# A change to a kernel

A Trainium2 kernel in raw Bass. Each change is traced through the code before it is run; then its result is given, and at the end why.

## The inputs

From the reference program:

~~~python
D_MODEL = 1024
BATCH = 1
SEQ = 512
DEPTH = 1
HEAD_DIM = 64
LRU_WIDTH = D_MODEL // 2
LRU_BLOCKS = 8
LRU_BLOCK_DIM = LRU_WIDTH // LRU_BLOCKS
CONV_WIDTH = 4
LRU_C = 8.0
NSA_HEADS = D_MODEL // 128
NSA_KV_HEADS = 2
NSA_GROUP = NSA_HEADS // NSA_KV_HEADS
NSA_WIDTH = NSA_HEADS * HEAD_DIM
NSA_KV_WIDTH = NSA_KV_HEADS * HEAD_DIM
CMP_LEN = 32
CMP_STRIDE = 16
SLC_LEN = 64
N_SELECT = 16
WINDOW = 512
SLC_Q_CHUNK = 32
FOX_HEADS = D_MODEL // 128
FOX_WIDTH = FOX_HEADS * HEAD_DIM
Q_BLOCK = 128
D_MIX = LRU_WIDTH + NSA_WIDTH + FOX_WIDTH
IN_SPLITS = (LRU_WIDTH, LRU_WIDTH,
             NSA_WIDTH, NSA_KV_WIDTH, NSA_KV_WIDTH, NSA_KV_WIDTH, NSA_KV_WIDTH, NSA_KV_WIDTH, NSA_KV_WIDTH,
             3 * NSA_HEADS, NSA_WIDTH,
             FOX_WIDTH, FOX_WIDTH, FOX_WIDTH, FOX_HEADS, FOX_WIDTH)
D_IN = sum(IN_SPLITS)
IN_OFFSETS = tuple(int(o) for o in np.cumsum(IN_SPLITS)[:-1])
NORM_EPS = 1e-6
NEG_INF = -1e30
FORCE_SCORE = 1e9
def setup_inputs(seed: int = 0) -> dict:
    key = jax.random.key(seed)
    ks = jax.random.split(key, 22)
    f32 = jnp.float32
    def nrm(k, shape, scale):
        return jax.random.normal(k, shape, f32) * scale
    L = DEPTH
    a0 = jax.random.uniform(ks[10], (L, LRU_WIDTH), f32, 0.9, 0.999)
    return {
        'x': nrm(ks[0], (BATCH, SEQ, D_MODEL), 1.0),
        'norm_g': 1.0 + nrm(ks[1], (L, D_MODEL), 0.1),
        'w_in': nrm(ks[2], (L, D_MODEL, D_IN), D_MODEL ** -0.5),
        'w_out': nrm(ks[3], (L, D_MIX, D_MODEL), D_MIX ** -0.5),
        'conv_w': nrm(ks[4], (L, CONV_WIDTH, LRU_WIDTH), CONV_WIDTH ** -0.5),
        'conv_b': nrm(ks[5], (L, LRU_WIDTH), 0.02),
        'lru_wa': nrm(ks[6], (L, LRU_BLOCKS, LRU_BLOCK_DIM, LRU_BLOCK_DIM), LRU_BLOCK_DIM ** -0.5),
        'lru_ba': nrm(ks[7], (L, LRU_WIDTH), 0.1),
        'lru_wx': nrm(ks[8], (L, LRU_BLOCKS, LRU_BLOCK_DIM, LRU_BLOCK_DIM), LRU_BLOCK_DIM ** -0.5),
        'lru_bx': nrm(ks[9], (L, LRU_WIDTH), 0.1),
        'lru_lambda': jnp.log(a0) - jnp.log1p(-a0),
        'nsa_q_g': 1.0 + nrm(ks[11], (L, HEAD_DIM), 0.1),
        'nsa_k_g': 1.0 + nrm(ks[12], (L, 3, HEAD_DIM), 0.1),
        'cmp_pe_k': nrm(ks[13], (L, CMP_LEN, HEAD_DIM), 0.1),
        'cmp_pe_v': nrm(ks[14], (L, CMP_LEN, HEAD_DIM), 0.1),
        'cmp_wk': nrm(ks[15], (L, CMP_LEN, HEAD_DIM, HEAD_DIM), (CMP_LEN * HEAD_DIM) ** -0.5),
        'cmp_wv': nrm(ks[16], (L, CMP_LEN, HEAD_DIM, HEAD_DIM), (CMP_LEN * HEAD_DIM) ** -0.5),
        'nsa_gate_b': nrm(ks[17], (L, 3 * NSA_HEADS), 0.1),
        'fox_q_g': 1.0 + nrm(ks[18], (L, HEAD_DIM), 0.1),
        'fox_k_g': 1.0 + nrm(ks[19], (L, HEAD_DIM), 0.1),
        'fox_f_b': 2.0 + nrm(ks[20], (L, FOX_HEADS), 0.5),
    }
def setup_inputs(seed=0):
    import zlib
    import numpy as np
    out = dict(_drawn_inputs(seed))
    spreads = {}
    factors = {'conv_b': 3.551,
     'lru_ba': 8.0,
     'lru_bx': 8.0,
     'nsa_q_g': 8.0,
     'nsa_k_g': 8.0,
     'cmp_pe_k': 8.0,
     'cmp_pe_v': 3.499,
     'nsa_gate_b': 8.0,
     'fox_q_g': 5.491,
     'fox_k_g': 5.369}
    for name, (base, spread) in spreads.items():
        noise = np.random.default_rng([zlib.crc32(name.encode()), seed]).standard_normal(out[name].shape)
        drawn = base * np.exp(spread * noise) if base else spread * noise
        out[name] = jnp.asarray(drawn.astype(out[name].dtype))
    for name, factor in factors.items():
        out[name] = (out[name] * factor).astype(out[name].dtype)
    return out
~~~

## The kernel

This version passes the check below. Parts that the changes do not touch are left out, as marked.

~~~python
from contextlib import ExitStack
import numpy as np
import concourse.bass as bass
from concourse import mybir
F32 = mybir.dt.float32
F32R = mybir.dt.float32r
BF16 = mybir.dt.bfloat16
ACT = mybir.ActivationFunctionType
ALU = mybir.AluOpType
AX = mybir.AxisListType
P = 128
SEQ, D = 512, 1024
HD = 64
KT = D // P
NT = SEQ // P
LRU_T = 512 // P
HEADS = 8
# ... lines 18 to 27 left out
CHUNKS = ([("u", j) for j in range(4)] + [("kc", 0), ("vc", 0), ("ks", 0), ("kw", 0)]
# ... lines 29 to 31 left out
N_IN = len(CHUNKS)
N_STREAM = N_IN + ET
AT = {x: c for c, x in enumerate(CHUNKS)}
NSA_NORMED = 6
NORMED = [c for c, (kind, _) in enumerate(CHUNKS) if kind in ("ks", "kw", "nq", "fq", "fk")]
# ... lines 37 to 40 left out
NSA_END = AT["zl", 3] + 1
FOX_END = AT["zn", 3] + 1
RAW, HL = 3, 4
AHEAD = 3
T_LAG, V_LAG = 5, 7
# ... lines 46 to 51 left out
COLS = {"u": 0, "zl": 512, "nq": 1024, "kc": 1536, "vc": 1664, "ks": 1792, "vs": 1920, "kw": 2048, "vw": 2176,
        "gl": 2304, "zn": 2328, "fq": 2840, "fk": 3352, "vf": 3864, "fl": 4376, "zf": 4384}
CH = {}
_at = 0
for _n, _w in (("norm_g", KT), ("conv_w", CONV * LRU_T), ("conv_b", LRU_T), ("ba", LRU_T), ("bx", 2 * LRU_T),
# ... lines 57 to 60 left out
CH_W = _at
IDENT, BLOCK, CAUSAL, CMPMASK, CONST_W = 0, P, 2 * P, 3 * P, 3 * P + NT * CMP_PAD
FIRST_Z = AT["zn", 0]
TAIL_AT = {AT["ks", 0]: ((0, 0), (0, 1)), AT["vn", 0]: ((0, 2),), AT["fq", 0]: ((1, 2), (2, 0)), AT["fq", 1]: ((2, 1),),
           AT["vf", 0]: ((2, 2),), AT["vf", 2]: ((3, 0), (3, 1), (3, 2))}
# ... lines 66 to 75 stand in the diff
    ctx = ExitStack()
    with ctx:
        def sem(name):
            return ctx.enter_context(nc.semaphore(name))
        def sb(name, shape, dt=F32, where=ctx):
            return where.enter_context(nc.sbuf_tensor(name, shape, dt))
        raw = sb("raw", [P, RAW, D])
        sb("wh_gap", [P, 16])
        wh = sb("wh", [P, HL, D], F32R)
        wl = sb("wl", [P, HL, D], F32R)
        cst = sb("cst", [P, CONST_W])
        chn = sb("chn", [P, CH_W])
# ... lines 88 to 96 left out
        qr = sb("qr", [P, 2, SEQ])
# ... lines 98 to 109 left out
        with ExitStack() as w:
            parts_nsa = sb("parts_nsa", [P, 4, SEQ], F32R, w)
# ... lines 112 to 118 left out
        with ExitStack() as v:
            xh = sb("xh", [P, KT, SEQ], F32R, v)
            xl = sb("xl", [P, KT, SEQ], F32R, v)
            with ExitStack() as m:
# ... lines 123 to 126 left out
                with ExitStack() as w:
                    x_raw = sb("x_raw", [P, KT, SEQ], F32, w)
# ... lines 129 to 142 left out
                with ExitStack() as w:
# ... lines 144 to 146 left out
                    with ExitStack() as p:
                        parts_fox = sb("parts_fox", [P, 4, SEQ], F32R, p)
# ... lines 149 to 156 left out
        with ExitStack() as v:
            x_res = sb("x_res", [P, NT, D], F32, v)
            y_out = sb("y_out", [P, NT, D], F32, v)
# ... lines 160 to 165 left out
        PTB = len(PT)
        OUT = (bank[2], bank[3])
        x_loaded = [sem(f"x_loaded{i}") for i in range(X_PARTS)]
# ... lines 169 to 177 stand in the diff
        proj_done, proj_read = sem("proj_done"), sem("proj_read")
        pad_ready = sem("pad_ready")
        conv_first, conv_done = sem("conv_first"), sem("conv_done")
# ... lines 181 to 192 left out
        k_cmp_n, k_cmp_hr, k_cmp_ready = sem("k_cmp_n"), sem("k_cmp_hr"), sem("k_cmp_ready")
        v_cmp_T, v_cmp_ready = sem("v_cmp_T"), sem("v_cmp_ready")
        sq_ready, sq_high, sq_low = sem("sq_ready"), sem("sq_high"), sem("sq_low")
# ... lines 196 to 202 stand in the diff
        rcp_ready, p_scaled = sem("rcp_ready"), sem("p_scaled")
        pT_ready, pT_dve, pT_act = sem("pT_ready"), sem("pT_dve"), sem("pT_act")
        av_done, pair_done = sem("av_done"), sem("pair_done")
# ... lines 206 to 208 left out
        def chain(eng, name):
            s, n = sem(name), [0]
            def link(ins):
                n[0] += 1
                ins.then_inc(s, 1)
                eng().wait_ge(s, n[0])
# ... lines 215 to 217 left out
        def width(c):
            return KT * VN_P if c < N_IN and CHUNKS[c][0] == "vn" else D
        def proj_bank(unit):
            first = max(proj_units(c) for c in (0, NSA_END, FOX_END) if proj_units(c) <= unit)
            return PROJ[(unit - first) % len(PROJ)]
        def wait_bank(eng, unit):
            if unit >= len(PROJ):
                eng.wait_ge(proj_read, unit - len(PROJ) + 1)
        def ahead(c):
            early = {AT["nq", 1]: (AT["vn", 0], AT["vn", 1]), AT["nq", 2]: (AT["vn", 2],), AT["nq", 3]: ()}
            return early.get(c, (c + AHEAD,))
        def norm_bank(n):
# ... lines 230 to 239 stand in the diff
            return o_nsa[:, k + 1, :] if k < NT - 1 else y_lru[:, k - (NT - 1), :] if k < KT - 1 else sq[:, :]
        def wait_x(eng, k):
            eng.wait_ge(x_loaded[k * X_PARTS // KT], 16)
# ... lines 243 to 254 left out
        def query_and_ones(h):
            if h // 2 in Q_SLOT:
                return wl[:, Q_SLOT[h // 2] % HL, h % 2 * SEQ:(h % 2 + 1) * SEQ]
            return q_first[:, h % 2, :]
        def wait_slot(eng, c):
            k = c - HL
            if k >= N_IN:
                eng.wait_ge(w_used, k - N_IN + 1)
            elif k >= 0:
                eng.wait_ge(proj_done, proj_units(k + 1))
# ... lines 265 to 310 left out
        def wait_pT(eng, u):
            if copied_by_act(u):
                eng.wait_ge(pT_act, sum(copied_by_act(x) for x in range(u + 1)))
            else:
                eng.wait_ge(pT_dve, sum(not copied_by_act(x) for x in range(u + 1)))
        def wait_pT_buffer(eng, u):
            w = u // PAIR_UNITS
            if w >= 2:
                eng.wait_ge(av_done, NT * (w - 1))
# ... lines 320 to 335 left out
        def _(sp):
            def load_w(c):
                if c >= N_STREAM:
                    return
                if c >= RAW:
                    sp.wait_ge(wl_ready, c - RAW + 1)
                src = (w_in[c] if c < N_IN else w_out[c - N_IN])[:, 0:width(c)]
                sp.dma_start(raw[:, c % RAW, 0:width(c)], src).then_inc(raw_loaded[c % RAW], 16)
            def stack(c):
                kind, j = CHUNKS[c]
                sp.wait_ge(l_ready, nth_normed(c) + 1)
                if nth_normed(c) == NSA_NORMED:
                    sp.wait_ge(s_ready, NSA_UNITS)
                parts = norm_parts(c)
                for s in range(2):
# ... lines 351 to 371 stand in the diff
                elif i > 0:
                    sp.wait_ge(s_ready, NSA_UNITS + PAIR_UNITS)
                for s in range(2):
                    own, other = half_of(s), half_of(1 - s)
                    dst = query_and_ones(2 * i + s)
                    sp.dma_start(dst[own, :].bitcast(F32), q_fox[own, 2 * i + s, :].bitcast(F32)).then_inc(q_placed[i], 16)
                    if i in Q_SLOT:
                        sp.dma_start(dst[other, :].bitcast(F32), q_first[other, s, :].bitcast(F32)).then_inc(q_placed[i], 16)
            def place_zeros():
                sp.wait_ge(cmp_prod, 2)
                sp.wait_ge(fox_consts, 4)
                for s in range(2):
                    other = half_of(1 - s)
                    sp.dma_start(k_fox[other, s::2, 1, :].bitcast(F32),
                                 q_first[other, s:s + 1, :].bitcast(F32).broadcast_to([HD, HEADS // 2, SEQ])
                                 ).then_inc(zeros_placed, 16)
            def place_c(i):
                sp.wait_ge(c_ready, 1)
                sp.wait_ge(zeros_placed, 32)
                for h in (2 * i, 2 * i + 1):
                    sp.dma_start(k_fox[const_rows(h % 2), h, 1, :].bitcast(F32),
                                 c_rows[h:h + 65:32, :].bitcast(F32)).then_inc(c_placed[i], 16)
            def pair_up(i):
                sp.wait_ge(proj_read, proj_units(AT["kc" if i == 0 else "vc", 0]) + 1)
                for g in range(KVH):
                    half = slice(g * HD, (g + 1) * HD)
                    sp.dma_start(kv_pair[0:HD, i, g, :], kv_cm[half, i, :]).then_inc(kv_shifted[i], 16)
                    sp.dma_start(kv_pair[HD:P, i, g, 0:SEQ - 1], kv_cm[half, i, 1:SEQ]).then_inc(kv_shifted[i], 16)
# ... lines 400 to 408 stand in the diff
            load_w(3)
            sp.wait_ge(xl_ready, KT)
            sp.dma_start(lru_w_sb[:, :, :, :], lru_w).then_inc(lru_w_loaded, 16)
# ... lines 412 to 423 stand in the diff
                        pair_up(0 if CHUNKS[k][0] == "kc" else 1)
                k = c - STACK_LAG
                if k == AT["fq", 2]:
                    place_queries(0)
                if k in NORMED:
# ... lines 429 to 431 left out
                if c == N_IN + 4:
                    sp.wait_ge(proj_done, proj_units(N_IN))
                    sp.dma_start(x_res[:, :, :], x_tok).then_inc(res_loaded, 16)
            for n, t in enumerate(OUT_ORDER):
                for half in range(2):
                    cols = slice(half * 512, (half + 1) * 512)
                    sp.wait_ge(out_ready, 2 * n + half + 1)
                    sp.dma_start(out[t * P:(t + 1) * P, cols], y_out[:, t, cols]).then_inc(stored, 16)
            sp.wait_ge(stored, 16 * 2 * NT)
        @block.gpsimd
        def _(pool):
            nc.gpsimd.memset(v_blocks[:, :, :], 0.0).then_inc(zeros_ready, 1)
            nc.gpsimd.memset(eps1, EPS)
            nc.gpsimd.memset(half_eps[:, 0:1], -0.5 * EPS)
            nc.gpsimd.memset(half_eps[:, 1:2], -32 * EPS)
            nc.gpsimd.memset(eps64, 64 * EPS)
# ... lines 448 to 456 stand in the diff
                nc.gpsimd.memset(tile_sel[t * QUARTER:t * QUARTER + 1, t, :], 1.0).then_inc(sel_set, 1)
            pool.wait_ge(sel_set, NT + 1)
# ... lines 459 to 462 left out
            pool.wait_ge(chan_loaded, 16)
            for i, name in enumerate(("pe_k", "pe_v")):
                nc.gpsimd.tensor_copy(kv_pair[:, i, KVH, 0:CMP_LEN:2],
                                      chn[:, CH[name]:CH[name] + CMP_LEN // 2]).then_inc(pe_placed, 1)
            pool.wait_ge(xl_ready, KT)
            pool.wait_ge(x_sq, len(VECTOR_SQUARES))
            pool.wait_ge(x_sq_act, len(ACT_SQUARES))
            for j in range(LRU_T):
                nc.gpsimd.memset(u_pad[j][:, 0:CONV - 1], 0.0).then_inc(pad_ready, 1)
            def scale_probs(first, last):
                for u in range(first, last):
# ... lines 474 to 478 left out
                    nc.gpsimd.tensor_scalar(p, p, rcp[:, q % R_RING, u % 2:u % 2 + 1], gate,
                                            ALU.mult, ALU.mult).then_inc(p_scaled, 1)
# ... lines 481 to 484 left out
        def _(act):
# ... lines 486 to 489 left out
            def split(c):
                if c >= N_STREAM:
                    return
                act.wait_ge(raw_loaded[c % RAW], 16 * (c // RAW + 1))
                wait_slot(act, c)
                act.activation(wh[:, c % HL, 0:width(c)], raw[:, c % RAW, 0:width(c)], ACT.Copy).then_inc(wh_ready, 1)
# ... lines 496 to 504 left out
            def before(c):
# ... lines 506 to 512 left out
                if c in NORMED:
                    act.wait_ge(proj_read, proj_units(c) + 1)
                    n = nth_normed(c)
                    if n >= 1:
# ... lines 517 to 522 stand in the diff
                if j >= 2:
                    act.wait_ge(zl_done, 2 * j - 3)
                act.activation(zl_gated(j), y_lru[:, j, :], ACT.Sigmoid).then_inc(zl_sig, 1)
            def lru_sigmoids(j):
# ... lines 527 to 530 left out
                    for b in range(2):
                        own, other = half_of(b), half_of(1 - b)
                        act.activation(ig[j][own, :], gate_banks(j)[1][other, :], ACT.Sigmoid,
                                       bias=ch("bx", 2 * j + b)[other]).then_inc(lru_sig, 1)
# ... lines 535 to 537 left out
            def norm_seeds(c):
                kind = CHUNKS[c][0]
                if c in NORMED:
                    n = nth_normed(c)
                    act.wait_ge(norm_mean, n + 1)
                    eighth = kind in ("nq", "fq")
                    if n >= 1:
                        act.wait_ge(normed, n)
# ... lines 546 to 548 left out
                    act.activation(work[:, :], std[:, :], ACT.Square).then_inc(norm_seed, 1)
            def norm_high(c):
                kind, j = CHUNKS[c]
# ... lines 552 to 560 stand in the diff
                for j in js:
                    act.activation(lru_root(j), tau[j][:, :], ACT.Sqrt, scale=4.0).then_inc(lru_sqrt, 1)
                act.preload_act_table_set("natural_log_exp_and_others")
# ... lines 564 to 569 left out
            def cmp_move(i):
# ... lines 571 to 573 left out
                act.activation(cmp_late[:, :, :], half_windows(i)[HD:P], ACT.Copy).then_inc(cmp_moved, 1)
            def read_tokens(c, first, last):
# ... lines 576 to 578 left out
                for t in range(first, last):
# ... lines 580 to 596 left out
            def zeros_and_ones():
                act.wait_ge(cmp_prod, 2)
                for h in range(2):
                    other = half_of(1 - h)
                    act.activation(query_and_ones(h)[other, :], mask_row[other, 0:1].broadcast_to([HD, SEQ]),
                                   ACT.Copy).then_inc(fox_consts, 1)
                for h in range(2):
                    act.wait_ge(fox_consts, h + 1)
                    rows = const_rows(h)
                    act.activation(query_and_ones(h)[rows, :], one1[rows, :].broadcast_to([3, SEQ]),
                                   ACT.Copy).then_inc(fox_consts, 1)
            def place_log():
                act.wait_ge(log_T, 1)
                for t in range(NT):
                    act.activation(log_f[:, t * P:(t + 1) * P], PT[0][t * FG_W:t * FG_W + HEADS, 0:P],
                                   ACT.Copy).then_inc(log_placed, 1)
# ... lines 613 to 619 stand in the diff
            def z_gate(c):
                i = c - FIRST_Z
                act.wait_ge(proj_read, proj_units(c) + 1)
# ... lines 623 to 629 left out
            def older_high(i):
                for e in older_outputs(i):
                    dst, src = output_tile(e)
                    if e >= LRU_T:
                        act.wait_ge(y_ready, e - LRU_T + 1)
                    act.activation(dst(yh), src, ACT.Copy).then_inc(yh_ready, 1)
            def fox_high(i):
                act.wait_ge(y_ready, i + 1)
                act.activation(yh[:, LRU_T + i, :], z_raw(i), ACT.Copy).then_inc(yh_ready, 1)
# ... lines 639 to 651 left out
            def attention(first, last):
                for s, inside in steps(first, last):
                    u = inside(s - T_LAG)
                    if u is not None and copied_by_act(u):
                        act.wait_ge(pT_ready, u + 1)
                        wait_pT_buffer(act, u)
                        act.activation(pT_of(u), PT[u % PTB][:, 0:(unit(u)[3] + 1) * P], ACT.Copy).then_inc(pT_act, 1)
                    if inside(s) is not None:
                        unit_exp(s)
                    if s == 2 * PAIR_UNITS + T_LAG:
# ... lines 662 to 667 stand in the diff
            def high_x(k):
# ... lines 669 to 676 stand in the diff
            for k in ACT_SQUARES:
                act.activation(x_square(k), x_raw[:, k, :], ACT.Square).then_inc(x_sq_act, 1)
            split(2)
            lam = chn[:, CH["lam"]:CH["lam"] + LRU_T]
# ... lines 681 to 684 left out
            link(act.activation(rms, MEAN[:, 0:P], ACT.Ln, bias=eps1, scale=1.0 / D))
            link(act.activation(rms, rms, ACT.Exp, scale=-0.5))
            act.activation(rms_sq, rms, ACT.Square)
            act.activation(rms_w, MEAN[:, 0:P], ACT.Identity, bias=half_eps[:, 0:1],
                           scale=-0.5 / D).then_inc(rms_seed, 1)
            for c in range(NSA_END):
# ... lines 691 to 708 left out
                if c == AT["vn", 0]:
                    norm_seeds(c - 1)
                    act.wait_ge(k_cmp_n, 1)
                    for half in (slice(0, HD), slice(HD, P)):
                        act.activation(k_cmp_h[half], k_cmp[:, :, :], ACT.Copy).then_inc(k_cmp_hr, 1)
# ... lines 714 to 791 left out
        def _(dve):
# ... lines 793 to 795 left out
            def evac(c):
# ... lines 797 to 807 left out
                elif kind in ("zn", "zf"):
                    i = c - FIRST_Z
                    dst = z_raw(i)
                    if i == 0:
                        dve.wait_ge(l_ready, len(NORMED))
# ... lines 813 to 816 left out
                else:
                    n = nth_normed(c)
                    dst = qr[:, n % 2, :]
                    if n >= 2:
                        dve.wait_ge(l_ready, n - 1)
                dve.tensor_tensor(dst, proj_bank(unit)[:, :], rstd_bc[:, :], ALU.mult).then_inc(proj_read, 1)
# ... lines 823 to 837 left out
            def split_low(c):
                if c >= N_STREAM:
                    return
                dve.wait_ge(wh_ready, c + 1)
                cols = slice(0, width(c))
                dve.tensor_tensor(wl[:, c % HL, cols], raw[:, c % RAW, cols], wh[:, c % HL, cols].bitcast(F32),
                                  ALU.subtract).then_inc(wl_ready, 1)
            def zl_gate(j):
                dve.wait_ge(zl_sig, j + 1)
                dve.tensor_tensor(y_lru[:, j, :], y_lru[:, j, :], zl_gated(j), ALU.mult).then_inc(zl_done, 1)
            def lru_output(j):
                dve.wait_ge(zl_done, j + 1)
                dve.wait_ge(lru_h, j + 1)
                dve.tensor_tensor(y_lru[:, j, :], y_lru[:, j, :], lru_state(j), ALU.mult).then_inc(lru_out, 1)
            def norm_root(c):
                if c in NORMED:
                    n = nth_normed(c)
                    dve.wait_ge(norm_seed, n + 1)
                    scale = 64.0 if CHUNKS[c][0] in ("nq", "fq") else 1.0
                    link(dve.scalar_tensor_tensor(work[:, :], norm_bank(n), EPS, work[:, :], ALU.add, ALU.mult))
                    link(dve.scalar_tensor_tensor(std[:, :], work[:, :], -3.0 / scale, std[:, :], ALU.add, ALU.mult))
            def norm(c):
                if c in NORMED:
                    n = nth_normed(c)
                    dve.scalar_tensor_tensor(qr[:, n % 2, :], qr[:, n % 2, :], ch(GAIN[CHUNKS[c][0]]), std[:, :],
                                             ALU.mult, ALU.mult).then_inc(normed, 1)
            def low_parts(c):
                if c in NORMED:
# ... lines 866 to 872 stand in the diff
                    parts = norm_parts(c)
                    dve.wait_ge(sq_high, nth_normed(c) + 1)
                    dve.tensor_tensor(parts[:, 1, :], sq[:, :], parts[:, 0, :].bitcast(F32),
                                      ALU.subtract).then_inc(sq_low, 1)
            def gate_sums():
                dve.wait_ge(proj_read, proj_units(AT["vn", 2]))
                bias = chn[:, CH["fg_b"]:CH["fg_b"] + FG_W].unsqueeze(1).broadcast_to([P, NT, FG_W])
# ... lines 880 to 885 left out
            def log_sigmoid():
# ... lines 887 to 889 left out
                dve.tensor_tensor(gates[:, :, 0:HEADS], f, gates[:, :, 0:HEADS], ALU.subtract).then_inc(log_ready, 1)
            def forget_gates():
                one, b = std[96:96 + HEADS, :], work[0:HEADS, :]
                mid = std[0:HEADS, :].bitcast(F32R)
                dve.wait_ge(normed, len(NORMED))
# ... lines 895 to 903 left out
            def gate_input(j):
                dve.wait_ge(lru_sig, 3 * j + 3)
                dve.tensor_tensor(ig[j][:, :], ig[j][:, :], xc[j][:, :], ALU.mult).then_inc(lru_ix, 1)
            def scale_input(j):
                dve.wait_ge(lru_ix, j + 1)
                dve.wait_ge(lru_sqrt, j + 1)
                dve.tensor_tensor(ig[j][:, :], ig[j][:, :], lru_root(j), ALU.mult).then_inc(lru_ixs, 1)
            def lru_tail(j, part):
# ... lines 912 to 917 left out
                elif part == 1:
                    link(dve.scalar_tensor_tensor(g, g, -1.0, d, ALU.mult, ALU.mult))
                    dve.scalar_tensor_tensor(d, t, 1.0, d, ALU.subtract, ALU.mult).then_inc(lru_decay, 1)
                    dve.wait_ge(lru_decay, j + 1)
                else:
                    dve.tensor_tensor_scan(h, d, g, 0.0, ALU.mult, ALU.add).then_inc(lru_h, 1)
# ... lines 924 to 938 left out
            def cmp_transposed(t):
                dve.wait_ge(cmp_pT, t + 1)
                if t == 0:
                    dve.wait_ge(normed, 6)
# ... lines 943 to 945 left out
            def cmp_norm():
# ... lines 947 to 950 left out
                dve.scalar_tensor_tensor(kc, kc, ch("kcmp_g")[0:HD], ky, ALU.mult, ALU.mult).then_inc(k_cmp_n, 1)
            def cmp_low():
                dve.wait_ge(k_cmp_hr, 2)
                for half in (slice(0, HD), slice(HD, P)):
                    dve.tensor_tensor(k_cmp_l[half], k_cmp[:, :, :], k_cmp_h[0:HD].bitcast(F32),
                                      ALU.subtract).then_inc(k_cmp_ready, 1)
            def cmp_probs(t):
# ... lines 958 to 962 left out
                if t == 0:
                    dve.wait_ge(l_ready, 6)
# ... lines 965 to 970 left out
                dve.tensor_tensor(p3, p3, mx.unsqueeze(2).broadcast_to([P, HEADS, CMP_PAD]),
                                  ALU.subtract).then_inc(cmp_shift, 1)
# ... lines 973 to 987 left out
                dve.tensor_tensor(p3, p3, rc.unsqueeze(2).broadcast_to([P, HEADS, CMP_PAD]),
                                  ALU.mult).then_inc(cmp_p, 1)
# ... lines 990 to 1002 left out
            def z_times_o(c):
# ... lines 1004 to 1008 left out
                if i < 4:
                    dve.tensor_tensor(o_nsa[:, i, :], z, o_nsa[:, i, :], ALU.mult).then_inc(y_ready, 1)
                else:
                    dve.tensor_tensor(z, z, o_fox[:, i - 4, :], ALU.mult).then_inc(y_ready, 1)
            def older_low(i):
                for e in older_outputs(i):
                    dst, src = output_tile(e)
                    dve.wait_ge(yh_ready, split_outputs(e))
                    dve.tensor_tensor(dst(yl), src, dst(yh).bitcast(F32), ALU.subtract).then_inc(yl_ready, 1)
            def fox_low(i):
                dve.wait_ge(yh_ready, split_outputs(LRU_T + i))
                dve.tensor_tensor(yl[:, LRU_T + i, :], z_raw(i), yh[:, LRU_T + i, :].bitcast(F32),
                                  ALU.subtract).then_inc(yl_ready, 1)
# ... lines 1022 to 1033 left out
            def attention(first, last):
                for s, inside in steps(first, last):
# ... lines 1036 to 1045 left out
                    if first > 0 and s == last + 1:
                        z_times_o(FOX_END - 2)
                    if s == 1:
                        cmp_transposed(NT - 1)
                    u = inside(s - T_LAG)
# ... lines 1051 to 1056 left out
                    if u is not None and u % 2:
                        q = u // 2
                        dve.wait_ge(p_ready, u + 1)
                        if q >= R_RING:
                            dve.wait_ge(p_scaled, 2 * (q - R_RING) + 2)
                        dve.reciprocal(rcp[:, q % R_RING, :], rsum[:, q % R_RING, :]).then_inc(rcp_ready, 1)
                    if first == 0 and s == last + T_LAG:
                        split_low(NSA_END + 1)
                    if s == last + T_LAG:
                        split_low((NSA_END if first == 0 else FOX_END) - 1 + AHEAD)
                    if first == 0 and s == last + T_LAG:
                        lru_tail(1, 0)
                        lru_tail(1, 1)
                    v = values_step(first, last, s - 1)
                    if v is not None and NT - 1 in v[1]:
                        finish_pair(v[0])
            def low_x(k):
                dve.wait_ge(xh_ready, k + 1)
                dve.scalar_tensor_tensor(xl[:, k, :], x_raw[:, k, :], ch("norm_g", k), xh[:, k, :].bitcast(F32),
# ... lines 1076 to 1083 stand in the diff
            split_low(1)
            for k in VECTOR_SQUARES:
                dve.tensor_tensor(x_square(k), x_raw[:, k, :], x_raw[:, k, :], ALU.mult).then_inc(x_sq, 1)
            split_low(2)
            dve.wait_ge(lam_act, 1)
            lam = chn[:, CH["lam"]:CH["lam"] + LRU_T]
            link(dve.tensor_scalar(csp[:, 0, :], lam, -1.0, 0.0, ALU.mult, ALU.max))
            link(dve.tensor_tensor(csp[:, 0, :], csp[:, 0, :], csp[:, 1, :], ALU.add))
            dve.tensor_scalar(csp[:, 0, :], csp[:, 0, :], 4.0, None, ALU.mult).then_inc(csp_ready, 1)
            for first, n, scale in (("nq_g", 2, 64.0), ("ks_g", 3, 1.0)):
                g = chn[:, CH[first]:CH[first] + n]
                link(dve.tensor_scalar(g, g, -0.5 * scale, None, ALU.mult))
            dve.wait_ge(rms_seed, 1)
            link(dve.tensor_tensor(rms_w, rms_sq, rms_w, ALU.mult))
            dve.scalar_tensor_tensor(rms, rms_w, 1.5, rms, ALU.add, ALU.mult).then_inc(rms_ready, 1)
# ... lines 1099 to 1152 left out
            for c in range(NSA_END, FOX_END):
                before(c)
                norm_root(c - 1)
                if c == NSA_END:
# ... lines 1157 to 1159 left out
                if NSA_END < c < FOX_END - 2 and CHUNKS[c][0] != "zn":
                    split_low(c + AHEAD)
# ... lines 1162 to 1164 left out
                if c > NSA_END:
# ... lines 1166 to 1168 left out
                    lru_output(2)
                if c == AT["vf", 3]:
                    zl_gate(LRU_T - 1)
# ... lines 1172 to 1184 stand in the diff
                evac(c)
                z_times_o(c - 1)
                older_low(i)
                split_low(c + AHEAD)
                if i > 4:
                    fox_low(i - 1)
            z_times_o(N_IN - 1)
            fox_low(7)
            for e in range(ET):
                split_low(N_IN + e + AHEAD)
# ... lines 1195 to 1202 left out
        def _(pe):
            def project(c):
                kind, j = CHUNKS[c]
                slot = c % HL
                if kind in TOKEN_MAJOR:
# ... lines 1208 to 1210 left out
                    pe.wait_ge(wl_ready, c + n)
                    hi, lo = (w[:, slot:slot + n, 0:width(c)].rearrange("p s (k c) -> p k s c", k=KT) for w in (wh, wl))
# ... lines 1213 to 1236 left out
                pe.wait_ge(wl_ready, c + 1)
                for k in range(KT):
                    if k == KT // 2 and c == AT["kc", 0]:
                        gates_of(2)
                    if k == KT - 1 and c - 1 in NORMED:
# ... lines 1242 to 1244 left out
                    if k == KT // 2 - 1 and c == AT["zl", 1]:
                        cmp_transpose(0)
                    hi, lo = wh[:, slot, k * P:(k + 1) * P], wl[:, slot, k * P:(k + 1) * P]
                    pe.matmul(dst, hi, xh[:, k, :], start=(k == 0), stop=False)
                    pe.matmul(dst, hi, xl[:, k, :], start=False, stop=False)
                    mm = pe.matmul(dst, lo, xh[:, k, :], start=False, stop=(k == KT - 1))
# ... lines 1251 to 1268 stand in the diff
                mm.then_inc(proj_done, 1)
            def second_chunk(dst):
                hi, lo = ([w[:, 1, k * P:(k + 1) * P] for k in range(KT)] for w in (wh, wl))
                pe.wait_ge(wh_ready, 2)
                for k in range(3):
                    pe.matmul(dst, hi[k], xh[:, k, :], start=(k == 0), stop=False)
                    pe.matmul(dst, hi[k], xl[:, k, :], start=False, stop=False)
                pe.wait_ge(wl_ready, 2)
                for k in range(3):
                    pe.matmul(dst, lo[k], xh[:, k, :], start=False, stop=False)
                for k in range(3, KT):
                    if k == 4:
                        x_sums()
                    if k == KT - 1:
                        spread_rstd()
                    pe.matmul(dst, hi[k], xh[:, k, :], start=False, stop=False)
                    pe.matmul(dst, hi[k], xl[:, k, :], start=False, stop=False)
                    mm = pe.matmul(dst, lo[k], xh[:, k, :], start=False, stop=(k == KT - 1))
# ... lines 1287 to 1293 stand in the diff
                    for t in range(NT):
                        mm = pe.matmul(MEAN[t * QUARTER:(t + 1) * QUARTER, 0:P], ones[:, 0:QUARTER],
                                       x_square(k)[:, t * P:(t + 1) * P], start=(k == 0), stop=(k == KT - 1))
                mm.then_inc(x_sum, 1)
            def spread_rstd():
                pe.wait_ge(rms_ready, 1)
                pe.wait_ge(sel_set, NT + 1)
# ... lines 1301 to 1304 left out
            def head_mean(c):
                n = nth_normed(c)
                pe.wait_ge(sq_low, n + 1)
                if n >= 2:
                    pe.wait_ge(normed, n - 1)
                parts = norm_parts(c)
                pe.matmul(norm_bank(n), block_r[:, :], parts[:, 0, :], start=True, stop=False)
                pe.matmul(norm_bank(n), block_r[:, :], parts[:, 1, :], start=False, stop=True).then_inc(norm_mean, 1)
            def gates_of(j):
# ... lines 1314 to 1318 left out
                for i in range(2):
                    for b in range(2):
                        own, dst = half_of(b), half_of(b if i == 0 else 1 - b)
                        mm = pe.matmul(gate_banks(j)[i][dst, :], lru_w_sb[own, i, j, :], xc[j][own, :],
# ... lines 1323 to 1330 left out
                                   start=(j == 0), stop=(j == CMP_STRIDE // 2 - 1))
                mm.then_inc(cmp_prod, 1)
# ... lines 1333 to 1344 stand in the diff
                mm.then_inc(cmp_s, 1)
            def cmp_transpose(t):
# ... lines 1347 to 1351 left out
                for g in range(KVH):
                    mm = pe.transpose(PT[0][:, g * P:(g + 1) * P], qr[:, t % 2, g * P:(g + 1) * P], ident)
# ... lines 1354 to 1365 left out
            def unit_scores(u):
# ... lines 1367 to 1373 left out
                if u in (2, NSA_UNITS + 2):
                    pe.wait_ge(proj_read, proj_units(NSA_END if u == 2 else FOX_END) - 1)
                if u in (3, NSA_UNITS + 3):
                    pe.wait_ge(proj_read, proj_units(NSA_END if u == 3 else FOX_END))
# ... lines 1378 to 1425 left out
            pe.wait_ge(zeros_ready, 1)
# ... lines 1427 to 1457 left out
            for c in range(NSA_END, FOX_END):
                if c == NSA_END + 2:
                    wait_pT(pe, NSA_UNITS - 1)
                if c > NSA_END:
                    project(c)
                if c == AT["fk", 0]:
                    wait_pT(pe, NSA_UNITS - 2)
                    pe.wait_ge(log_ready, 1)
# ... lines 1466 to 1472 stand in the diff
                if c == FOX_END + 2:
                    wait_pT(pe, UNITS - 1)
                if c > FOX_END:
                    project(c)
            for e in range(ET):
                c = N_IN + e
                pe.wait_ge(wl_ready, c + 1)
                pe.wait_ge(yl_ready, split_outputs(e))
                for n, t in enumerate(OUT_ORDER):
                    if e == 0 and t == 1:
                        pe.wait_ge(pair_done, HEADS)
                    if e == 0 and t == 0:
                        pe.wait_ge(proj_read, proj_units(N_IN) - 1)
                    if e == 0 and t == 3:
                        pe.wait_ge(proj_read, proj_units(N_IN))
# ... lines 1488 to 1498 left out
def pack(x, norm_g, w_in, w_out, conv_w, conv_b, lru_wa, lru_ba, lru_wx, lru_bx, lru_lambda, nsa_q_g, nsa_k_g,
# ... lines 1500 to 1512 left out
    chan = np.zeros((P, CH_W), f)
# ... lines 1514 to 1563 left out
~~~

## The check

Each version is built for the chip and then run in the instruction-level simulator with its race detector on. The run must end, and the outputs must be finite and agree with the reference within bounds. A version can fail by a data race, a semaphore race, a deadlock, NaN or inf, wrong values, a read of memory that it has not written, or a refusal by the build. The simulator fills memory that was never written with NaN and refuses most reads of bytes that still belong to an earlier tile.

## Change 1, to the kernel above

~~~diff
--- before.py
+++ after.py
@@ -66,10 +66,11 @@
 OUT_ORDER = (2, 1, 0, 3)
 Q_SLOT = {1: N_IN - 2, 2: N_IN - 1}
 STACK_LAG = 6
-POOL_SQUARES, ACT_SQUARES, VECTOR_SQUARES = (0, 1), (2, 3, 4, 5), (6, 7)
-X_PARTS = KT // 2
+ACT_SQUARES, VECTOR_SQUARES = (0, 1, 2, 3, 4, 5), (6, 7)
+X_PARTS = KT
 QUARTER = P // NT
 WARM_UP = 12
+HALF = D // 2
 GATES_AT = {("u", 2): 0, ("u", 3): 1, ("kc", 0): 3}
 GAIN = {"ks": "ks_g", "kw": "kw_g", "nq": "nq_g", "fq": "fq_g", "fk": "fk_g"}
 def program(nc, xT, x_tok, w_in, w_out, chan, const, lru_w, cmp_w, out):
@@ -169,9 +170,10 @@
         const_loaded, chan_loaded = sem("const_loaded"), sem("chan_loaded")
         lru_w_loaded, cmp_w_loaded = sem("lru_w_loaded"), sem("cmp_w_loaded")
         raw_loaded = [sem(f"raw_loaded{i}") for i in range(RAW)]
+        half_loaded, wh_half, wl_half = sem("half_loaded"), sem("wh_half"), sem("wl_half")
         wh_ready, wl_ready, w_used = sem("wh_ready"), sem("wl_ready"), sem("w_used")
         xh_ready, xl_ready, x_sq = sem("xh_ready"), sem("xl_ready"), sem("x_sq")
-        x_sq_pool, x_sq_act, sel_set, zeros_ready = sem("x_sq_pool"), sem("x_sq_act"), sem("sel_set"), sem("zeros_ready")
+        x_sq_act, sel_set, zeros_ready = sem("x_sq_act"), sem("sel_set"), sem("zeros_ready")
         x_sum, rms_seed, rms_ready = sem("x_sum"), sem("rms_seed"), sem("rms_ready")
         rstd_spread, rcol_ready, rstd_ready = sem("rstd_spread"), sem("rcol_ready"), sem("rstd_ready")
         small_consts = sem("small_consts")
@@ -196,7 +198,7 @@
         norm_mean, norm_seed = sem("norm_mean"), sem("norm_seed")
         c_placed, zeros_placed = [sem(f"c_placed{i}") for i in range(HEADS // 2)], sem("zeros_placed")
         q_placed, fox_consts = [sem(f"q_placed{i}") for i in range(HEADS // 2)], sem("fox_consts")
-        normed, h_ready, l_ready, stacked = sem("normed"), sem("h_ready"), sem("l_ready"), sem("stacked")
+        normed, h_ready, l_ready, stacked = sem("normed"), sem("h_ready"), sem("l_ready"), [sem("stacked_even"), sem("stacked_odd")]
         cmp_s, cmp_shift, cmp_exp, cmp_p = sem("cmp_s"), sem("cmp_shift"), sem("cmp_exp"), sem("cmp_p")
         cmp_pT, cmp_pT_sb, cmp_o, cmp_o_read = sem("cmp_pT"), sem("cmp_pT_sb"), sem("cmp_o"), sem("cmp_o_read")
         s_ready, max_ready, p_ready = sem("s_ready"), sem("max_ready"), sem("p_ready")
@@ -230,10 +232,13 @@
             return (NORM_W if n % 2 else MEAN)[:, :]
         def nth_normed(c):
             return NORMED.index(c)
-        def stack_copies(c):
-            return 4 * c
+        COPIES = 4 * 16
+        def wait_stacked(eng, n):
+            eng.wait_ge(stacked[0], COPIES * ((n + 1) // 2))
+            eng.wait_ge(stacked[1], COPIES * (n // 2))
         def norm_parts(c):
-            return parts_nsa if nth_normed(c) < NSA_NORMED else parts_fox
+            n = nth_normed(c)
+            return (parts_nsa if n < NSA_NORMED else parts_fox)[:, 2 * (n % 2):2 * (n % 2) + 2, :]
         tile_sel = o_nsa[:, 0, :].rearrange("p (t q) -> p t q", t=NT)
         rms, rms_sq, rms_w = (work[:, i * P:(i + 1) * P] for i in range(3))
         def x_square(k):
@@ -351,21 +356,21 @@
                     own, other = half_of(s), half_of(1 - s)
                     if kind in ("nq", "fq"):
                         q = (q_nsa if kind == "nq" else q_fox)[:, 2 * j + s, :]
-                        copies = ((q[own, :], parts[own, 2, :]), (q[other, :], parts[own, 3, :]))
+                        copies = ((q[own, :], parts[own, 0, :]), (q[other, :], parts[own, 1, :]))
                     elif kind == "fk":
                         k = k_fox[:, 2 * j + s, :, :]
-                        copies = ((k[own, :, :], parts[own, 2:4, :]), (k[other, 0, :], parts[own, 2, :]))
+                        copies = ((k[own, :, :], parts[own, :, :]), (k[other, 0, :], parts[own, 0, :]))
                     else:
                         k = k_nsa[:, s + (KVH if kind == "kw" else 0), :, :]
-                        copies = ((k[own, :, :], parts[own, 2:4, :]), (k[other, :, :], parts[own, 2:4, :]))
+                        copies = ((k[own, :, :], parts[own, :, :]), (k[other, :, :], parts[own, :, :]))
                     for dst, src in copies:
-                        sp.dma_start(dst.bitcast(F32), src.bitcast(F32)).then_inc(stacked, 16)
+                        sp.dma_start(dst.bitcast(F32), src.bitcast(F32)).then_inc(stacked[nth_normed(c) % 2], 16)
             def place_queries(i):
                 if i == 0:
-                    sp.wait_ge(stacked, 16 * stack_copies(nth_normed(AT["fq", 1]) + 1))
+                    sp.wait_ge(stacked[0], COPIES * (nth_normed(AT["fq", 0]) // 2 + 1))
                     sp.wait_ge(cmp_prod, 2)
                 else:
-                    sp.wait_ge(stacked, 16 * stack_copies(len(NORMED)))
+                    wait_stacked(sp, len(NORMED))
                 if i in Q_SLOT:
                     sp.wait_ge(fox_consts, 4)
                     sp.wait_ge(proj_done, proj_units(Q_SLOT[i] - HL + 1))
@@ -400,9 +405,6 @@
             for i in range(X_PARTS):
                 part = slice(i * KT // X_PARTS, (i + 1) * KT // X_PARTS)
                 sp.dma_start(x_raw[:, part, :], xT[:, part, :]).then_inc(x_loaded[i], 16)
-                if i == 0:
-                    sp.dma_start(chn[:, :], chan).then_inc(chan_loaded, 16)
-                    load_w(0)
             load_w(1)
             load_w(2)
             sp.dma_start(cst[:, :], const).then_inc(const_loaded, 16)
@@ -412,12 +414,13 @@
             sp.dma_start(cmp_w_sb[:, :, :, :], cmp_w).then_inc(cmp_w_loaded, 16)
             for c in range(4, N_STREAM + 6):
                 if c == N_IN - 1:
-                    place_c(0)
+                    place_queries(1)
+                    for i in range(HEADS // 2):
+                        place_c(i)
+                    place_queries(2)
+                if c == N_IN:
+                    place_queries(3)
                 load_w(c)
-                if c == N_IN:
-                    for i in range(1, HEADS // 2):
-                        place_c(i)
-                        place_queries(i)
                 k = c - 5
                 if 0 <= k < N_IN:
                     if CHUNKS[k][0] in ("kc", "vc"):
@@ -448,9 +451,6 @@
             nc.gpsimd.memset(one1, 1.0).then_inc(small_consts, 1)
             nc.gpsimd.memset(ones, 1.0).then_inc(ones_ready, 1)
             nc.gpsimd.memset(mask_row[:, 0:SEQ - P], 0.0)
-            for k in POOL_SQUARES:
-                wait_x(pool, k)
-                nc.gpsimd.tensor_tensor(x_square(k), x_raw[:, k, :], x_raw[:, k, :], ALU.mult).then_inc(x_sq_pool, 1)
             nc.gpsimd.memset(tile_sel, 0.0).then_inc(sel_set, 1)
             pool.wait_ge(sel_set, 1)
             for t in range(NT):
@@ -517,6 +517,8 @@
                         act.wait_ge(norm_mean, n)
                     act.activation(sq[:, :], qr[:, n % 2, :], ACT.Square).then_inc(sq_ready, 1)
                     act.wait_ge(sq_ready, n + 1)
+                    if n >= 2:
+                        act.wait_ge(stacked[n % 2], COPIES * (n // 2))
                     act.activation(norm_parts(c)[:, 0, :], sq[:, :], ACT.Copy).then_inc(sq_high, 1)
             def zl_sigmoid(j):
                 act.wait_ge(proj_read, proj_units(AT["zl", j]) + 1)
@@ -552,9 +554,7 @@
                 if c in NORMED:
                     n = nth_normed(c)
                     act.wait_ge(normed, n + 1)
-                    if n >= 1:
-                        act.wait_ge(stacked, 16 * stack_copies(n))
-                    act.activation(norm_parts(c)[:, 2, :], qr[:, n % 2, :], ACT.Copy).then_inc(h_ready, 1)
+                    act.activation(norm_parts(c)[:, 0, :], qr[:, n % 2, :], ACT.Copy).then_inc(h_ready, 1)
             def lru_roots(js):
                 act.wait_ge(lru_tau, max(js) + 1)
                 act.wait_ge(conv_done, max(js) + 1)
@@ -613,7 +613,7 @@
             def cmp_out_read(t):
                 act.wait_ge(cmp_o, t + 1)
                 if t == 0:
-                    act.wait_ge(stacked, 16 * stack_copies(NSA_NORMED))
+                    wait_stacked(act, NSA_NORMED)
                 act.activation(o_nsa[:, :, t * P:(t + 1) * P],
                                OUT[t % 2][:, :].rearrange("p (i q) -> p i q", i=HEADS // 2),
                                ACT.Copy).then_inc(cmp_o_read, 1)
@@ -662,6 +662,9 @@
                         cmp_out_read(NT - 1)
                     if first > 0 and s == last + T_LAG:
                         split(FOX_END - 1 + AHEAD)
+            act.dma_start(chn[:, :], chan).then_inc(chan_loaded, 16)
+            act.dma_start(raw[:, 0, 0:HALF], w_in[0][:, 0:HALF]).then_inc(half_loaded, 16)
+            act.dma_start(raw[:, 0, HALF:D], w_in[0][:, HALF:D]).then_inc(raw_loaded[0], 16)
             act.preload_act_table_set("natural_log_exp_and_others")
             act.wait_ge(chan_loaded, 16)
             act.wait_ge(small_consts, 1)
@@ -669,8 +672,11 @@
                 wait_x(act, k)
                 act.activation(xh[:, k, :], x_raw[:, k, :], ACT.Copy, scale=ch("norm_g", k)).then_inc(xh_ready, 1)
             high_x(0)
+            act.wait_ge(half_loaded, 16)
+            act.activation(wh[:, 0, 0:HALF], raw[:, 0, 0:HALF], ACT.Copy).then_inc(wh_half, 1)
             high_x(1)
-            split(0)
+            act.wait_ge(raw_loaded[0], 16)
+            act.activation(wh[:, 0, HALF:D], raw[:, 0, HALF:D], ACT.Copy).then_inc(wh_ready, 1)
             for k in range(2, KT):
                 high_x(k)
             split(1)
@@ -866,7 +872,7 @@
                     n = nth_normed(c)
                     parts = norm_parts(c)
                     dve.wait_ge(h_ready, n + 1)
-                    dve.tensor_tensor(parts[:, 3, :], qr[:, n % 2, :], parts[:, 2, :].bitcast(F32),
+                    dve.tensor_tensor(parts[:, 1, :], qr[:, n % 2, :], parts[:, 0, :].bitcast(F32),
                                       ALU.subtract).then_inc(l_ready, 1)
             def square_low(c):
                 if c in NORMED:
@@ -1076,8 +1082,13 @@
                                          ALU.mult, ALU.subtract).then_inc(xl_ready, 1)
             dve.wait_ge(chan_loaded, 16)
             low_x(0)
+            dve.wait_ge(wh_half, 1)
+            dve.tensor_tensor(wl[:, 0, 0:HALF], raw[:, 0, 0:HALF], wh[:, 0, 0:HALF].bitcast(F32),
+                              ALU.subtract).then_inc(wl_half, 1)
             low_x(1)
-            split_low(0)
+            dve.wait_ge(wh_ready, 1)
+            dve.tensor_tensor(wl[:, 0, HALF:D], raw[:, 0, HALF:D], wh[:, 0, HALF:D].bitcast(F32),
+                              ALU.subtract).then_inc(wl_ready, 1)
             for k in range(2, KT):
                 wait_x(dve, k)
                 low_x(k)
@@ -1172,13 +1183,12 @@
                     lru_output(LRU_T - 1)
                 if c == FIRST_Z + 1:
                     forget_gates()
-                if c == FOX_END - 2:
-                    split_low(c + AHEAD)
                 if CHUNKS[c][0] == "zn" and c < FOX_END - 2:
                     z_times_o(c)
                 if c == NSA_END or CHUNKS[c][0] == "zn" and c < FOX_END - 2:
                     split_low(c + AHEAD)
             attention(NSA_UNITS, UNITS)
+            split_low(FOX_END - 2 + AHEAD)
             dve.wait_ge(s_ready, UNITS)
             for c in range(FOX_END, N_IN):
                 i = c - FIRST_Z
@@ -1251,18 +1261,22 @@
                 mm.then_inc(proj_done, 1)
             def first_chunk(dst):
                 hi, lo = ([w[:, 0, k * P:(k + 1) * P] for k in range(KT)] for w in (wh, wl))
-                pe.wait_ge(wh_ready, 1)
+                pe.wait_ge(wh_half, 1)
                 for k in range(2):
                     pe.wait_ge(xh_ready, k + 1)
                     pe.matmul(dst, hi[k], xh[:, k, :], start=(k == 0), stop=False)
+                    if k == 0:
+                        pe.wait_ge(wl_half, 1)
+                    pe.matmul(dst, lo[k], xh[:, k, :], start=False, stop=False)
                     pe.wait_ge(xl_ready, k + 1)
                     pe.matmul(dst, hi[k], xl[:, k, :], start=False, stop=False)
-                pe.wait_ge(wl_ready, 1)
-                for k in range(2):
-                    pe.matmul(dst, lo[k], xh[:, k, :], start=False, stop=False)
                 for k in range(2, KT):
                     pe.wait_ge(xh_ready, k + 1)
+                    if k == KT // 2:
+                        pe.wait_ge(wh_ready, 1)
                     pe.matmul(dst, hi[k], xh[:, k, :], start=False, stop=False)
+                    if k == KT // 2:
+                        pe.wait_ge(wl_ready, 1)
                     pe.matmul(dst, lo[k], xh[:, k, :], start=False, stop=False)
                     pe.wait_ge(xl_ready, k + 1)
                     mm = pe.matmul(dst, hi[k], xl[:, k, :], start=False, stop=(k == KT - 1))
@@ -1287,7 +1301,6 @@
                 mm.then_inc(proj_done, 1)
             def x_sums():
                 pe.wait_ge(ones_ready, 1)
-                pe.wait_ge(x_sq_pool, len(POOL_SQUARES))
                 pe.wait_ge(x_sq_act, len(ACT_SQUARES))
                 pe.wait_ge(x_sq, len(VECTOR_SQUARES))
                 for k in range(KT):
@@ -1333,12 +1346,12 @@
             def cmp_scores(t):
                 if t == 0:
                     pe.wait_ge(k_cmp_ready, 2)
-                    pe.wait_ge(l_ready, 6)
-                    pe.wait_ge(stacked, 16 * stack_copies(6))
-                    pe.wait_ge(normed, 6)
+                    wait_stacked(pe, NSA_NORMED - 1)
                 if t >= 2:
                     pe.wait_ge(cmp_shift, t - 1)
                 for h in range(HEADS):
+                    if (t, h) == (0, HEADS - 2):
+                        wait_stacked(pe, NSA_NORMED)
                     dst = SCORE[t % 2][:, 2 * h * CMP_PAD:2 * (h + 1) * CMP_PAD].rearrange("p (i n) -> p i n", i=2)
                     mm = pe.matmul(dst, q_nsa[:, h, t * P:(t + 1) * P], k_cmp_parts[:, h // GROUP, :, :],
                                    start=True, stop=True)
@@ -1466,7 +1479,7 @@
                     pe.wait_ge(gates_ready, 1)
                     pe.transpose(PT[0][:, 0:P], gates[:, :, :].rearrange("p t c -> p (t c)"), ident).then_inc(log_T, 1)
             pe.wait_ge(l_ready, len(NORMED))
-            pe.wait_ge(stacked, 16 * stack_copies(len(NORMED)))
+            wait_stacked(pe, len(NORMED))
             pe.wait_ge(normed, len(NORMED))
             attention(NSA_UNITS, UNITS)
             for c in range(FOX_END, N_IN):
~~~

### Trace

**Step 1. The hunks in order.**
- Constants: pool squares removed, ACT squares become 0..5, `X_PARTS = 8`, `HALF = 512`.
- Semaphores: `half_loaded`, `wh_half`, `wl_half` added; `x_sq_pool` dropped; `stacked` becomes an even/odd pair.
- `norm_parts` becomes a two-row slice by parity of n; `COPIES = 64`; `wait_stacked` added.
- `stack` reads rows 0 and 1 and increments `stacked[n % 2]`; the `place_queries` waits change.
- SP: `chn` and chunk 0 loads removed; `place_c` and `place_queries` move to c = N_IN-1 and c = N_IN.
- Pool: squares removed.
- ACT: wait on `stacked` before the high square; `norm_high` writes row 0; `cmp_out_read` uses `wait_stacked`; ACT issues the `chn` load and two half loads of chunk 0; chunk 0 is split by halves.
- DVE: `low_parts` uses row 1; chunk 0 low halves; `split_low` at `c == FOX_END - 2` is removed and `split_low(FOX_END - 2 + AHEAD)` is placed after `attention(NSA_UNITS, UNITS)`.
- PE: `first_chunk` waits by halves; `x_sums` drops a wait; `cmp_scores` waits change; the last `stacked` wait changes.

**Step 2. Squares and x loads.** `wait_x` waits on `x_loaded[k * 8 // 8]`, one semaphore per slice, each at 16. ACT has passed `wait_x` for every k in `high_x` before the loop over `ACT_SQUARES`. `x_sums` waits for 6 ACT and 2 DVE squares, so all eight have a producer and a wait. `x_square(k)` for k = 0..2 is `o_nsa[:, 1..3]`, apart from `tile_sel` in `o_nsa[:, 0]`. `low_x(0)` and `low_x(1)` have no `wait_x`, but they wait on `xh_ready`, which ACT raises after its own `wait_x`.

**Step 3. Chunk 0 in halves.** ACT's two DMAs write columns 0:512 and 512:1024 of raw slot 0, each with its own semaphore. PE uses `hi[0..3]` and `lo[0..3]`, columns 0:512, after `wh_half` and `wl_half`. At k = 4 it waits `wh_ready >= 1` and `wl_ready >= 1`. `load_w(3)` rewrites raw slot 0 after `wl_ready >= 1`; DVE's first-half read precedes that increment, and DVE waited on both ACT reads. `raw_loaded[0]` gets 16 from ACT, then 16 from `load_w(3)`, matching `16 * (c // RAW + 1)` for c = 3. Nothing is lost here.

**Step 4. The parity ring.** For n = 0, 1, rows 0:2 and 2:4 are fresh. At n = 2 ACT waits `stacked[0] >= 64`, the four copies of n = 0, before writing row 0. At n = 5 it waits `stacked[1] >= 128`, for n = 1 and 3. Could copies of n fill that count early? They are issued only after `l_ready >= n + 1`, which follows this ACT write, so they cannot. `norm_high` rewrites row 0 after `normed`, which follows `norm_mean`, so PE has read the square parts. `square_low` and `low_parts` follow `sq_high` and `h_ready`. The ring holds.

**Step 5. SP reordering: can it deadlock?** `FIRST_Z` indexes zn0..3, zf0..3 as the last eight chunks, so FOX_END = N_IN-4. At c = N_IN-1, stacking has reached k = N_IN-8 = zn0, past every normed chunk. `place_queries(1)` waits `proj_done` through chunk N_IN-6 and `place_queries(2)` through N_IN-5; both were loaded earlier. `place_c` waits `c_ready`, and `forget_gates` runs before attention. `place_queries(3)` waits only for NSA units plus one pair. Then `load_w(N_IN)` runs. No cycle shows.

**Step 6. `cmp_scores`.** `wait_stacked(pe, 5)` covers n = 0..4, and the wait before head 6 covers n = 5, whose copies fill heads 6 and 7. The dropped `normed >= 6` might have protected a bank shared between `SCORE` and `NORM_W`; the bank definitions are left out, so this stays undecided.

**Step 7. The moved `split_low`.** Does the order of `wl_ready` increments still match chunk order? Write F = FOX_END. Before attention, zn0 and zn1 (c = F-4, F-3) run `split_low(c + AHEAD)`, giving chunks F-1 and F. The passing code then did F+1 at c = F-2. Inside attention stands `if s == last + T_LAG: split_low((NSA_END if first == 0 else FOX_END) - 1 + AHEAD)`, which is chunk F+2. The later loop starts at c = F with chunk F+3, so that in-attention line is the only printed place that makes F+2, and it still runs.

The new line after attention makes chunk F+1. The new order is therefore F, F+2, F+1, F+3. After chunk F, `wl_ready` is F+1. Chunk F+2 raises it to F+2 while chunk F+1's low half does not exist. Only the third call raises it to F+3.

**Step 8. Who trusts the value F+2?** SP: `load_w(F+4)` is `load_w(N_IN)`, with `sp.wait_ge(wl_ready, c - RAW + 1)` = F+2. It writes `raw[:, (F+4) % 3]`, the same slot as chunk F+1. That wait is met by chunk F+2's increment. DVE's `split_low(F+1)` then reads `raw[:, (F+1) % 3]`, with only `wh_ready` as its wait. Nothing orders the DMA write after that read. Between the two stand at least the rest of attention's steps and `finish_pair`, so the weights of chunk N_IN may even land first.

Could another SP wait close it? `place_queries(3)` waits for `s_ready` at NSA_UNITS + PAIR_UNITS, far before the end of attention, and comes before the load. No printed line closes it.

**Step 9. The PE side.** `project(F+1)` does `pe.wait_ge(wl_ready, c + 1)`, that is F+2, again met by chunk F+2. It then reads `wl[:, (F+1) % 4]`, while DVE's write of that slot has no ordering before it. The bank wait asks `proj_read` for a unit `len(PROJ)` back; `PROJ` is left out, so that wait is not counted on. This is a second race from the same cause. All the increments are from DVE in program order, so it is not a race among different incrementers; what lacks an order is the memory.

**Step 10. Weighing.** The halves of chunk 0, the ring and the SP order hold on the printed lines. The out-of-order `wl_ready` count leaves SP's DMA into raw and DVE's read of raw unordered on every schedule, with the PE read of `wl` beside it. Wrong values could follow, but the detector should meet the unordered access first. An undecided bank question in Step 6 would fall in the same class. The forecast is a data race.

Verdict before the run: it fails with a data race (chance of passing: 4 in 100).

### Result

The version failed with a data race.

~~~text
RaceCondition: Single-core race (core 0)
READ(raw) without proper synchronization with prior op WRITE(raw) that updates raw_loaded0 to 224, but this READ only waited on raw_loaded0 >= 208. The prior op is SDMA packets on HWDGE queue of SP (qSPDynamicHW) engines 0,1,2,3,4,5,6,7,8,9,10,11,12,13,14,15 (#135 on engine 0).
Prior Instruction I-265 :  SP DMACopy wait:S[wl_ready]>=37 out=[dt.float32@raw_set:[[3072, 128], [1, 1024]]] in=[dt.float32@in_w_out_set:[[1024, 128], [1, 1024]]] queue=qSPDynamicHW mode=Copy oob_is_err=True cce_op=AluOpType.bypass single_packet=False ant_dge_precooked=True  update:S[raw_loaded0]+=16
Current Instruction I-2800 : DVE TensorTensor wait:S[wh_ready]>=37 out=[dt.float32r@wl_set:[[4096, 128], [1, 1024]]] in=[dt.float32@raw_set:[[3072, 128], [1, 1024]], dt.float32@wh_set:[[4096, 128], [1, 1024]]] op=AluOpType.subtract  update:S[wl_ready]++1
~~~

## Trying a fix

Steps 7 and 8 found it: with `FOX_END` 35, I-2800 is `split_low(36)`, owed 208; I-265 is `load_w(39)`, freed at `wl_ready` 37 by chunk 37's subtract. Chunk 36 must precede 37; the NSA pair in `attention` already shows the place, which also mends step 9.

~~~diff
--- before.py
+++ after.py
@@ -1067,6 +1067,6 @@
                             dve.wait_ge(p_scaled, 2 * (q - R_RING) + 2)
                         dve.reciprocal(rcp[:, q % R_RING, :], rsum[:, q % R_RING, :]).then_inc(rcp_ready, 1)
-                    if first == 0 and s == last + T_LAG:
-                        split_low(NSA_END + 1)
+                    if s == last + T_LAG:
+                        split_low((NSA_END if first == 0 else FOX_END) + 1)
                     if s == last + T_LAG:
                         split_low((NSA_END if first == 0 else FOX_END) - 1 + AHEAD)
@@ -1189,5 +1189,4 @@
                     split_low(c + AHEAD)
             attention(NSA_UNITS, UNITS)
-            split_low(FOX_END - 2 + AHEAD)
             dve.wait_ge(s_ready, UNITS)
             for c in range(FOX_END, N_IN):
~~~

Chunk 36 now raises `wl_ready` to 37 and chunk 37 to 38, so `load_w(39)` follows the read of its raw slot, and `project(36)` follows the write of `wl`. The placements of queries precede `load_w(39)`, so the late increment should not close a cycle. The bank question of step 6 and the left-out lines remain risks, but the run had already reached the second attention without a report from them. Chance of passing: 88 in 100.

The patched version passed the check.

The run confirms that the reported race is gone and that no later fault showed; the patched version was not run on a chip. It cures the fault: the counts again follow chunk order, with no added wait. It gives up the call's place behind `attention(NSA_UNITS, UNITS)`, but not its move out of the loop before it. Putting the call back at `c == FOX_END - 2` would also restore the chunk order; that was not run with this change. The change's other hunks were not tested alone.

## Why change 1 failed

The rule comes from the code: `split_low(c)` ends in `.then_inc(wl_ready, 1)`, and its readers wait for a chunk number, so the calls must run in chunk order.

Before the change these lines were protected by `if c == FOX_END - 2: split_low(c + AHEAD)`, which ran before attention.

A chip would be exposed too (not run): engines synchronize only through semaphores, the Trainium skill's architecture page states, so DVE could subtract from chunk 39's weights.

The trace in hindsight. Step 7 decided it, with the order "F, F+2, F+1, F+3", and Step 8 followed it to the reported pair. One false statement: Step 5 says `place_queries(3)` "waits only for NSA units plus one pair", but for i > 0 the code also runs `wait_stacked(sp, len(NORMED))`; the verdict is unaffected. Step 5's chunk order rested on left-out lines; the message's numbers fit `FOX_END` = `N_IN` - 4 but do not prove it. Step 6's doubt about `normed` is settled for the simulator: the patched version still drops that wait. Step 9's second race, on `wl`, is likely but not named by the message; the patched version lacks it, since the count that PE waits for again includes chunk 36.

To carry over. When a change moves one of several calls that raise a shared counting semaphore, list the calls in their new order and check that each value waited for still means the item its waiter assumes, both for buffer reuse and for readers.
